# A change to a kernel

A Trainium2 kernel in raw Bass. Each change is traced through the code before it is run; then its result is given, and at the end why.

## The inputs

From the reference program:

~~~python
D_MODEL = 1024
BATCH = 1
SEQ = 512
DEPTH = 1
CHUNK = 64
HEAD_DIM = 64
SB_HEADS = 8
FOX_HEADS = 8
SB_WIDTH = SB_HEADS * HEAD_DIM
FOX_WIDTH = FOX_HEADS * HEAD_DIM
MIX_WIDTH = SB_WIDTH + FOX_WIDTH
FFN_HIDDEN = 2816
Q_BLOCK = 128
N_SUBLAYERS = 3
EPS = 1e-6
IN_COLS = 3 * SB_WIDTH + 4 * FOX_WIDTH + FOX_HEADS
kernel_name = 'hybrid_stickbreak_forgetting_macaron_block'
_drawn_inputs = setup_inputs
def setup_inputs(seed: int = 0) -> dict:
    key = jax.random.key(seed)
    ks = jax.random.split(key, 24)
    f32 = jnp.float32
    def nrm(k, shape, s):
        return jax.random.normal(k, shape, f32) * s
    def gain(k, shape):
        return 1.0 + 0.05 * jax.random.normal(k, shape, f32)
    d = D_MODEL
    return {
        'x': jax.random.normal(ks[0], (BATCH, SEQ, d), f32),
        'c': jax.random.normal(ks[1], (BATCH, d), f32),
        'w_ada': nrm(ks[2], (DEPTH, d, 3 * N_SUBLAYERS * d), 0.5 * d ** -0.5),
        'b_ada': nrm(ks[3], (DEPTH, 3 * N_SUBLAYERS * d), 0.02),
        'g_ffn1': gain(ks[4], (DEPTH, d)),
        'w_ffn1_up': nrm(ks[5], (DEPTH, d, 2 * FFN_HIDDEN), d ** -0.5),
        'w_ffn1_down': nrm(ks[6], (DEPTH, FFN_HIDDEN, d), FFN_HIDDEN ** -0.5),
        'g_mix': gain(ks[7], (DEPTH, d)),
        'w_in': nrm(ks[8], (DEPTH, d, IN_COLS), d ** -0.5),
        'b_forget': 2.0 + 0.5 * jax.random.normal(ks[9], (DEPTH, FOX_HEADS), f32),
        'g_fox_q': gain(ks[10], (DEPTH, HEAD_DIM)),
        'g_fox_k': gain(ks[11], (DEPTH, HEAD_DIM)),
        'g_sb_out': gain(ks[12], (DEPTH, SB_WIDTH)),
        'g_fox_out': gain(ks[13], (DEPTH, FOX_WIDTH)),
        'w_out': nrm(ks[14], (DEPTH, MIX_WIDTH, d), MIX_WIDTH ** -0.5),
        'g_ffn2': gain(ks[15], (DEPTH, d)),
        'w_ffn2_up': nrm(ks[16], (DEPTH, d, 2 * FFN_HIDDEN), d ** -0.5),
        'w_ffn2_down': nrm(ks[17], (DEPTH, FFN_HIDDEN, d), FFN_HIDDEN ** -0.5),
        'g_final': gain(ks[18], (d,)),
    }
def setup_inputs(seed=0):
    import zlib
    import numpy as np
    out = dict(_drawn_inputs(seed))
    spreads = {}
    factors = {'g_ffn1': 7.599,
     'g_mix': 3.992,
     'g_fox_q': 8.0,
     'g_fox_k': 8.0,
     'g_sb_out': 27.889,
     'g_fox_out': 42.478,
     'g_ffn2': 7.903}
    for name, (base, spread) in spreads.items():
        noise = np.random.default_rng([zlib.crc32(name.encode()), seed]).standard_normal(out[name].shape)
        drawn = base * np.exp(spread * noise) if base else spread * noise
        out[name] = __import__('jax').numpy.asarray(drawn.astype(out[name].dtype))
    for name, factor in factors.items():
        out[name] = (out[name] * factor).astype(out[name].dtype)
    return out
~~~

## The kernel

This version passes the check below. Parts that the changes do not touch are left out, as marked.

~~~python
from contextlib import ExitStack
import concourse.bass as bass
from concourse import mybir
ALU = mybir.AluOpType
ACT = mybir.ActivationFunctionType
F32 = mybir.dt.float32
F32R = mybir.dt.float32r
BF16 = mybir.dt.bfloat16
AX_X = mybir.AxisListType.X
EXP_LN_SET = "natural_log_exp_and_others"
P = 128
SEQ = 512
TB = SEQ // P
D = 1024
KC = D // P
FFN = 2816
FC = FFN // P
HD = 64
JOBS = 8
SBJ = 4
EPS = 1e-6
N_IDENT, N_CONSTS = 4, 15
NEG = -(2.0 ** 126)
WS = 1024
DOWN_PARTS = ((0, 8), (8, 8), (16, 6))
NAT_PARTS = ((0, 2), (2, 2), (4, 1), (5, 1)) + tuple((k, 2) for k in range(6, 22, 2))
NADA = 9 * KC
NBLOCK = 9
B_LOOP = 2
XR_BANK = (5, 6, 7, 0, 1, 2, 3, 0)
SCALE_A, SCALE_B, SHIFT_A, SHIFT_B = range(4)
UP_BLOCKS = (FC - 2) // 4
DOWN_CHUNKS = (3, 3, 2, 0)
T_UP1 = 0
T_DOWN1 = T_UP1 + 2 * FC
T_MIX = T_DOWN1 + 3 * KC
N_MIX = 4 * 2 + 2 * JOBS + (JOBS - SBJ)
T_OUT = T_MIX + N_MIX
T_UP2 = T_OUT + KC
T_DOWN2 = T_UP2 + 2 * FC
N_TILES = T_DOWN2 + 2 * len(NAT_PARTS)
RAW = 4
SPLIT = 2
UNITS = (
    ((0, 3, 0),),
    ((0, 2, 0), (0, 0, 384)),
    ((0, 1, 0), (1, 1, 256)),
    ((1, 2, 0), (1, 0, 384)),
    ((1, 3, 0),),
)
PT_BLOCKS = 13
ZERO_BLOCK = 11
def chunks():
    order = [(name[0], int(name[1])) for name in (
        "q0 k0 v0 q1 k1 q2 k2 v1 v2 q3 k3 q4 k4 q5 k5 g4 g5 v3 q6 k6 q7 k7 g6 g7").split()]
    out, tile = [], T_MIX
    for kind, n in order:
        out.append((kind, n, {"v": 0, "q": 0, "k": 1, "g": n % 2}[kind] + (6 if kind in "qk" and n <= 1 else 0), tile))
        tile += 2 if kind == "v" else 1
    assert tile == T_MIX + N_MIX
    return out
CHUNKS = chunks()
PERIOD = ("StPaamUdamvbtDTxxLxE", "SmPdaabTvtUtEamxDL")
LAG_STAT, LAG_BANK, LAG_TILE = 4, 1, 5
BEHIND = 18
def halves_due(p):
    return int(6 + 1.65 * min(p + 1, 5) + 1.55 * min(max(p - 4, 0), 20) + 0.95 * max(p - 24, 0))
def mixer_steps():
    steps, norms, chains, evacs, splits = [], [], [], [], []
    array = {"proj": 12, "out": 12, "scores": 4, "values": 4, "turn": 2}
    spent, since = [0], {}
    def emit(*step):
        steps.append(step)
        spent[0] += array.get(step[0], 0)
    def banks_of(c):
        return (0, 1) if CHUNKS[c][0] == "v" else (CHUNKS[c][2],)
    def move(force=False):
        if not chains or (chains[0][0][0] == "stat" and not force and spent[0] - since["chain"] < LAG_STAT):
            return
        stage = chains[0].pop(0)
        emit(*stage)
        since["chain"] = since[stage] = spent[0]
        if stage[0] == "scale" and norms[stage[1]][2] is not None:
            for b in banks_of(norms[stage[1]][2]):
                since[b] = spent[0]
        if not chains[0]:
            chains.pop(0)
    def tick(force=False):
        if evacs:
            for b in banks_of(evacs[0][1]):
                since[b] = spent[0]
            emit(*evacs.pop(0))
        move(force)
    def head_norm(kind, n, chunk=None):
        m = len(norms)
        norms.append((kind, n, chunk))
        chains.append([("square", m), ("stat", m), ("scale", m), ("part", m)])
    queue = [(c, part, half) for c, chunk in enumerate(CHUNKS)
             for part in range(2 if chunk[0] == "v" else 1) for half in range(2)]
    queue += [("out", n, k0) for k0 in (0, 4) for n in range(2)]
    total = len(queue)
    def unread():
        return ([c for _, c in evacs]
                + [norms[chain[0][1]][2] for chain in chains
                   if chain[0][0] != "forget" and norms[chain[0][1]][2] is not None and chain[0][0] != "part"])
    def proj(force=True):
        c, part, half = queue[0]
        if c == "out":
            job = min(half + 4, KC - 1) - 1
            ready = [m for m, norm in enumerate(norms) if norm[:2] == ("o", job) and ("part", m) in steps]
            if not ready or not force and (
                    spent[0] - since["part", ready[0]] < LAG_BANK or evacs
                    or spent[0] - since.get(("tile", T_OUT + part), -LAG_TILE) < LAG_TILE):
                return False
            while evacs:
                tick(True)
            emit("out", part, half, min(half + 4, KC - 1))
            queue.pop(0)
            return True
        kind, n, _, tile = CHUNKS[c]
        if half == 0 and not force and spent[0] - since.get(("tile", tile + part), -LAG_TILE) < LAG_TILE:
            return False
        if part == half == 0:
            if not force and (any(set(banks_of(c)) & set(banks_of(x)) for x in unread())
                              or any(spent[0] - since.get(b, -LAG_BANK) < LAG_BANK for b in banks_of(c))):
                return False
            while any(set(banks_of(c)) & set(banks_of(x)) for x in unread()):
                tick(True)
        queue.pop(0)
        emit("proj", tile + part, c, half)
        if half == 1:
            splits.append(("split", tile + part + SPLIT))
            if kind != "v" or part == 1:
                if kind in "qk" and n >= SBJ:
                    head_norm(kind, n, c)
                else:
                    evacs.append(("evac", c))
        return True
    def made_first(j):
        return ([("evac", c) for c, chunk in enumerate(CHUNKS) if chunk[0] in "qk" and chunk[1] == j < SBJ]
                + [("part", m) for m, norm in enumerate(norms) if norm[0] in "qk" and norm[1] == j])
    def split():
        for step in splits:
            emit(*step)
            since["tile", step[1]] = spent[0]
        splits.clear()
    for _ in range(4):
        proj()
    for _ in range(2):
        steps.append(evacs.pop(0))
    split()
    chains.append([("forget", n) for n in range(6)])
    for _ in range(2):
        proj()
        tick(True)
    split()
    units = [(j, u) for j in range(JOBS) for u in range(5)]
    for p, (j, u) in enumerate(units):
        before = units[p - 1] if p else None
        due = min(total, halves_due(p))
        while u == 0 and any(step in made_first(j) for step in evacs + [chain[-1] for chain in chains]):
            tick(True)
        for item in PERIOD[0 if j < SBJ else 1]:
            if item == "S":
                emit("scores", j, u)
            elif item == "P":
                emit("prep", j, u)
            elif item == "U":
                emit("sum", j, u)
            elif item == "E":
                emit("exp", j, u)
            elif item == "T" and before:
                emit("turn", *before)
            elif item == "L" and before:
                emit("unload", *before)
            elif item == "v" and u == 1 and j:
                emit("values", j - 1, 1)
                head_norm("o", j - 1)
            elif item == "v" and u == 4:
                emit("values", j, 0)
            elif item in "dD" and u == 4 and SBJ <= j + 1 < JOBS:
                emit("decay", j + 1, "dD".index(item))
            elif item == "a" and total - len(queue) < due:
                proj(total - len(queue) < due - BEHIND)
# ... lines 185 to 215 left out
STEPS, NORMS = mixer_steps()
# ... lines 217 to 219 left out
):
    ctx = ExitStack()
    with ctx:
        def sem(name):
            return ctx.enter_context(nc.semaphore(name))
        slab = ctx.enter_context(nc.sbuf_tensor("slab", [P, 207 * 256], F32))
        top = [0]
        def size(shape, dt):
            n = 2 if dt == BF16 else 4
            for s in shape[1:]:
                n *= s
            return -(-n // 32) * 32
        def at(name, shape, dt, offset):
            return nc.alloc_sbuf_tensor_at(name, shape, dt, offset=slab_base + offset)
        def keep(name, shape, dt=F32):
            t = at(name, shape, dt, top[0])
            top[0] += size(shape, dt)
            return t
# ... lines 238 to 312 left out
        bank = [ctx.enter_context(nc.psum_tensor(f"bank{i}", [P, SEQ], F32)) for i in range(8)]
# ... lines 314 to 343 left out
        g_copy, g_exp, g_ln, g_ready = sem("g_copy"), sem("g_exp"), sem("g_ln"), sem("g_ready")
        s_done, relu_done, abs_done, eneg_done, e_ready, scan_done, d_ready, p_ready_sb = (
            sem("s_done"), sem("relu_done"), sem("abs_done"), sem("eneg_done"), sem("e_ready"),
            sem("scan_done"), sem("d_ready"), sem("p_ready_sb"))
        even_scored = sem("even_scored")
# ... lines 349 to 365 left out
        def col(row, n=1):
            return vcol[:, row:row + n]
        R_BADA, R_G = 0, (NADA, NADA + KC, NADA + 2 * KC)
        R_GO = NADA + 3 * KC
        R_C = R_GO + JOBS
        R_GQ, R_GK = R_C + KC, R_C + KC + 1
        def tile8(buf, slot, k=KC):
            return buf[:, slot, 0:WS].rearrange("p (k n) -> p k n", k=KC)[:, 0:k, :]
        def tile4(buf, slot):
            return buf[:, slot, :].rearrange("p (k n) -> p k n", k=4)
        def tile2(buf, slot):
            return buf[:, slot, :].rearrange("p (k n) -> p k n", k=2)
        def turned(u):
            if u in (0, 4):
                return [(u // 4, slice(3, 13, 3), slice(0, 4))]
            if u in (1, 3):
                return [(u // 3, slice(2, 9, 3), slice(0, 3)), (u // 3, slice(0, 1), slice(3, 4))]
            return [(0, slice(1, 5, 3), slice(0, 2)), (1, slice(1, 5, 3), slice(2, 4))]
        def blocks(b, which):
            return b[:].rearrange("p (b n) -> p b n", n=P)[:, which, :]
        def landed(t, r):
            return 4 * t + 16 - 4 * r
        def norm_of(what, j):
            return [n for n, e in enumerate(NORMS) if e[0:2] == (what, j)][0]
# ... lines 390 to 405 left out
        def z_read(unit):
            return (d_ready, unit + 1) if unit < 5 * SBJ else (max_done, unit - 5 * SBJ + 1)
        def tile_used(t):
            half, n = divmod(t - T_DOWN2, len(NAT_PARTS))
            if half >= 0 and n == len(NAT_PARTS) - 1:
                return out_acc, TB * (half + 1)
            return w_used, t + 1 - max(half, 0)
        def stat_uses(until):
            n = 0
            for step in STEPS:
                n += step[0] in ("stat", "decay")
                if step == until:
                    return n
# ... lines 419 to 423 left out
            def link(ins):
                made[0] += 1
                ins.then_inc(consts, 1)
                pool.wait_ge(consts, made[0])
            def select(buf, compare, fill, base, width):
                link(g.affine_select(out=buf[:], in_=buf[:], compare_op=compare, fill=fill, base=base,
                                     pattern=[[-1, width]], channel_multiplier=1))
# ... lines 431 to 444 left out
            def repeat_k(j):
                pool.wait_ge(*k_made(j))
                g.dma_start(k_hh[j % 2][HD:P, 0, :].bitcast(F32), k_hh[j % 2][0:HD, 0, :].bitcast(F32))\
                    .then_inc(k_twice[j % 2], 16)
                g.dma_start(k_hh[j % 2][0:HD, 1, :].bitcast(F32), k_hh[j % 2][HD:P, 1, :].bitcast(F32))\
                    .then_inc(k_twice[j % 2], 16)
# ... lines 451 to 475 left out
            def load_w(t, slot, dst, src):
                sp.wait_ge(w_lo_done, t - RAW + 1)
                sp.dma_start(dst, src).then_inc(w_in_sem[slot], 16)
            def load_up(ffn, base, f, j):
                for half in range(2):
                    load_w(base + 2 * f + half, 2 * j + half, tile8(w_raw, 2 * j + half),
                           up_v[ffn][:, :, bass.ds(f * P + half * FFN, P)])
            def load_up_first(n):
                c0 = n // 2 * P + n % 2 * FFN
                sp.dma_start(tile8(w_raw, n), up_v[0][:, :, c0:c0 + P]).then_inc(w_in_sem[n], 16)
            def load_ada(block, k):
                sp.wait_ge(ada_mul, KC * block + k - 1)
                sp.dma_start(ada_w[:, k % 2, :], ada_v[:, k, bass.ds(block * D, D)]).then_inc(ada_in[k % 2], 16)
            def load_piece(p):
                c0 = (p < 2) * D + p % 2 * SEQ
                for n in range(KC // 2):
                    sp.dma_start(ada_first[:, p, 2 * n:2 * n + 2, :], ada_v[:, 2 * n:2 * n + 2, c0:c0 + SEQ])\
                      .then_inc(piece_in[p][n], 16)
# ... lines 494 to 548 left out
        def _(pe):
            mm = nc.tensor.matmul
            def three(dst, wh, wl, xh, xl, start, stop, skip=False):
                mm(dst, wh, xh, start=start, stop=False, skip_group_check=skip)
                mm(dst, wh, xl, start=False, stop=False, skip_group_check=skip)
                return mm(dst, wl, xh, start=False, stop=stop, skip_group_check=skip)
            def split_ready(t):
                pe.wait_ge(w_lo_done, t + 1)
# ... lines 557 to 570 left out
            def scale_columns(p):
                pe.wait_ge(row_kept, p + 1)
                for j in range(4):
                    last = mm(bank[7 - 3 * p][:, j:j + 1], scale_line[0:1, p, j * P:(j + 1) * P], ones[0:1, :],
                              start=True, stop=True)
                last.then_inc(ada_col, 1)
            def shift_columns(p):
                pe.wait_ge(ada_mul, KC * (p - 1))
                for j in range(4):
                    last = mm(bank[4 + p - (p % 2) * 2][:, j:j + 1], ada_acc[:, p % 2 * SEQ + j * P:p % 2 * SEQ + (j + 1) * P],
                              ones[:], start=True, stop=True)
                last.then_inc(ada_col, 1)
# ... lines 583 to 589 left out
            def warm(n, b=6):
                for _ in range(n):
                    mm(bank[b][:].rearrange("p (b n) -> p b n", n=P), ident_bf[:],
                       ident_bf[:].rearrange("p (o n) -> p o n", o=1).broadcast_to([P, 4, P]), start=True, stop=True)
# ... lines 594 to 639 left out
            def tile_chunk(base, n, k, hi2, lo2):
                hi, lo = (w_hi, w_lo) if n < SPLIT else (hi2, lo2)
                if k == 0:
                    split_ready(base + n)
                return three(bank[2 * (n % 2) + n // 2][:], tile8(hi, n % 2)[:, k, :], tile8(lo, n % 2)[:, k, :],
                             h_hi[:, k, :], h_lo[:, k, :], k == 0, k == KC - 1)
# ... lines 646 to 720 left out
            for step in STEPS:
# ... lines 722 to 765 left out
                elif kind == "scores":
# ... lines 767 to 779 left out
                    for h, i, c0 in UNITS[u]:
# ... lines 781 to 786 left out
                        if u == 2 and h == 0:
                            last.then_inc(even_scored, 1)
                            pe.wait_ge(even_scored, j + 1)
                    last.then_inc(s_done, 1)
                elif kind == "turn":
                    _, j, u = step
# ... lines 793 to 858 left out
            def start_with_x(tb, half):
                for b in range(4):
                    mm(bank[4 * half + tb][:, b * P:(b + 1) * P], xT[:, 4 * half + b, tb * P:(tb + 1) * P], ident[:],
                       start=b == 0, stop=False, skip_group_check=True)
# ... lines 863 to 899 left out
        def _(act):
# ... lines 901 to 923 left out
            def square_nat(tb):
                act.wait_ge(x_in[tb], 16)
                a((tmp_a if tb % 2 == 0 else tmp_b)[:].rearrange("p b n -> p (b n)"), x_nat[:, tb, :], ACT.Square,
                  accum_out=small[:, 16 + tb:17 + tb]).then_inc(nat_sq, 1)
            def keep_x(k):
                act.wait_ge(x_turned, k + 1)
                a(xT[:, k, :], bank[k % 4][:], ACT.Copy).then_inc(x_upd, 1)
# ... lines 931 to 945 left out
            def make_rstd(s):
                act.wait_ge(sum_done, s)
                a(rstd[:], bank[3 if s == 2 else 6][:], ACT.Ln, bias=EPS, scale=1.0 / D).then_inc(ln_done, 1)
                act.wait_ge(ln_done, s)
                a(rstd[:], rstd[:], ACT.Exp, scale=-0.5).then_inc(rstd_done, 1)
            def make_h_chunk(s, k):
                n = KC * s + k
                act.wait_ge(xn_done, n + 1)
                a(h_hi[:, k, :], tmp[:, k % 4, :], ACT.Identity,
                  bias=ada[:, 3 * KC * s + k:3 * KC * s + k + 1]).then_inc(h_hi_done, 1)
            def make_h(s):
                for k in range(KC):
                    make_h_chunk(s, k)
                    if s == 2 and k == 0:
                        split_first(T_UP2 + 3, w3_hi)
            def split_first(t, hi):
                act.wait_ge(w_in_sem[t % RAW], landed(t, t % RAW))
                a(hi[:, t % SPLIT, :], w_raw[:, t % RAW, :], ACT.Copy).then_inc(w_hi_done, 1)
            def keep_xr(k):
                act.wait_ge(xr_turned, k + 1)
                if k == 0:
                    act.wait_ge(x_turned, KC)
                a(xr[:, k, :], bank[XR_BANK[k]][:], ACT.Copy).then_inc(xr_ready, 1)
            def split_up(n):
                act.wait_ge(w_in_sem[n], 16)
                if n == 2:
                    act.wait_ge(xr_turned, KC)
                a((w_hi if n < 2 else w2_hi)[:, n % SPLIT, :], w_raw[:, n, :], ACT.Copy).then_inc(w_hi_done, 1)
            def keep_line(p):
                act.wait_ge(row_up, p + 1)
                a(scale_line[0:1, p, :], bank[4 + p][0:1, :], ACT.Copy).then_inc(row_kept, 1)
            def h_first(k):
                act.wait_ge(ada_out, 2 if k < 4 else 4)
                act.wait_ge(amp_done, 1 if k < 4 else 2)
                a(h_hi[:, k, :], xr[:, k, :], ACT.Identity, bias=ada[:, k:k + 1], scale=amp[:, k:k + 1])\
                    .then_inc(h_hi_done, 1)
            def silu_first(f):
                act.wait_ge(w_used, 2 * f + 1)
                act.wait_ge(h_done, KC)
                a(tmp_a[:, f, :], bank[f][:], ACT.Silu).then_inc(silu_done, 1)
# ... lines 986 to 999 left out
            def hidden_high(f, j, hid0):
                act.wait_ge(hid_f32, hid0 + f + 1)
                a(hid_hi[:, bass.ds(f, 1), :], tmp_b[:, j:j + 1, :], ACT.Copy).then_inc(hid_hi_done, 1)
# ... lines 1003 to 1027 left out
                        t = T_DOWN1 + 3 * j + part
                        if part == 2:
                            act.wait_ge(x_upd, n + KC + 1)
                            act.wait_ge(sq_added, n + 1)
                            a(tmp_a[:, j % 2:j % 2 + 1, :], xT[:, bass.ds(n, 1), :], ACT.Square).then_inc(sq_done, 1)
                        split_hi(12 * i + t + SPLIT, (t + SPLIT) % SPLIT, (t + SPLIT) % RAW)
            make_rstd(1)
            for k in range(KC):
                make_h_chunk(1, k)
                if k == 2:
                    t = T_MIX + 2
                    act.wait_ge(w_in_sem[t % RAW], landed(t, t % RAW))
                    act.wait_ge(ada_out, NBLOCK + 2)
                    a(w4_hi[:], w_raw[:, t % RAW, :], ACT.Copy).then_inc(w_hi_done, 1)
            f_z, f_e = ssum[0:JOBS, :], nrm[0:JOBS, :]
            stats = 0
            n_hi = 0
            gates = 0
            for step in STEPS:
                kind = step[0]
                if kind == "split":
                    if step[1] > T_MIX + 2:
                        split_hi(step[1])
                elif kind == "more":
                    act.wait_ge(s_done, 5 * JOBS)
                    split_first(T_OUT + step[1], w3_hi)
                elif kind == "forget":
                    if step[1] == 1:
                        act.wait_ge(f_sum, 2)
                        a(f_e, f_z, ACT.Abs).then_inc(f_act, 1)
                        act.wait_ge(f_act, 1)
                        a(f_e, f_e, ACT.Exp, scale=-1.0).then_inc(f_act, 1)
                    elif step[1] == 2:
                        act.wait_ge(f_act, 2)
                        a(f_e, f_e, ACT.Ln, bias=1.0).then_inc(f_act, 1)
                    elif step[1] == 4:
                        act.wait_ge(f_dve, 3)
                        act.wait_ge(mix_zero, 5)
                        a(f_cum[0:JOBS, :], f_e, ACT.Copy).then_inc(f_act, 1)
                elif kind == "evac":
                    ci = step[1]
                    what, n, b, tile = CHUNKS[ci]
                    act.wait_ge(w_used, tile + (2 if what == "v" else 1))
                    if what == "v":
                        if n >= 2:
                            act.wait_ge(pv_done, 4 * n - 4)
                        for half in range(2):
                            a(v_hi[:, n % 2, 4 * half:4 * half + 4, 0:3:2, :],
                              bank[half][:].rearrange("p (t h d) -> p t h d", h=2, d=HD), ACT.Copy)\
                                .then_inc(chunk_hi, 1)
                            n_hi += 1
                    elif what == "g":
                        act.wait_ge(g_copy, gates + 1)
                        a(sig[:, n % 2, :], sig[:, n % 2, :], ACT.Exp, scale=-1.0).then_inc(g_exp, 1)
                        act.wait_ge(g_exp, gates + 1)
                        a(sig[:, n % 2, :], sig[:, n % 2, :], ACT.Ln, bias=1.0).then_inc(g_ln, 1)
                        act.wait_ge(g_ln, gates + 1)
                        a(sig[:, n % 2, :], sig[:, n % 2, :], ACT.Exp, scale=-1.0).then_inc(g_ready, 1)
                        gates += 1
                    else:
                        if n >= 2:
                            act.wait_ge(s_done, 5 * (n - 1))
                        for h in range(2):
                            rows = slice(h * HD, (h + 1) * HD)
                            if what == "q":
                                last = a(q_st[rows, n % 2, h, :], bank[b][rows, :], ACT.Copy, scale=0.125)
                            else:
                                last = a(k_hh[n % 2][rows, h, :], bank[b][rows, :], ACT.Copy)
                        last.then_inc(chunk_hi, 1)
                        n_hi += 1
                elif kind == "square":
                    m = step[1]
                    what, n, ci = NORMS[m]
                    if what == "o":
                        act.wait_ge(pv_done, 2 * n + 2)
                    else:
                        act.wait_ge(w_used, CHUNKS[ci][3] + 1)
                    if m:
                        act.wait_ge(stat_done, stats)
                    else:
                        act.wait_ge(f_dve, 4)
                    a(ssum[:], bank[6 if what == "o" else CHUNKS[ci][2]][:], ACT.Square).then_inc(nsq_done, 1)
                elif kind == "stat":
                    m = step[1]
                    stats += 1
                    act.wait_ge(stat_done, stats)
                    if m:
                        act.wait_ge(nrm_f32, m)
                    a(rstd[:], bank[7][:], ACT.Ln, bias=EPS).then_inc(stat_read, 1)
                    act.wait_ge(stat_read, stats)
                    a(rstd[:], rstd[:], ACT.Exp, scale=-0.5).then_inc(nrstd_done, 1)
                elif kind == "part":
                    m = step[1]
                    what, n, ci = NORMS[m]
                    if what == "o":
                        if n >= SBJ:
                            act.wait_ge(nrm_gated, n - SBJ + 1)
                        else:
                            act.wait_ge(nrm_f32, m + 1)
                        a(o_hi[:, n, :], nrm[:], ACT.Copy, scale=col(R_GO + n)).then_inc(nrm_hi, 1)
                    else:
                        act.wait_ge(nrm_f32, m + 1)
                        act.wait_ge(s_done, 5 * (n - 1))
                        for h in range(2):
                            rows = slice(h * HD, (h + 1) * HD)
                            if what == "q":
                                last = a(q_st[rows, n % 2, h, :], nrm[rows, :], ACT.Copy, scale=gq8[rows, :])
                            else:
                                last = a(k_hh[n % 2][rows, h, :], nrm[rows, :], ACT.Copy, scale=col(R_GK)[rows, :])
                        last.then_inc(nrm_hi, 1)
                elif kind == "decay":
                    _, j, h = step
                    stats += 1
                    act.wait_ge(stat_done, stats)
                    if j > SBJ:
                        act.wait_ge(*z_read(5 * j - 1))
                    a(f_keys[:, h, :], bank[7][:], ACT.Copy).then_inc(stat_read, 1)
                elif kind == "prep" and step[1] < SBJ:
                    unit = 5 * step[1] + step[2]
                    buf = tmp_a[:, unit % 2, :]
                    act.wait_ge(relu_done, unit + 1)
                    if unit >= 2:
                        act.wait_ge(scan_done, unit - 1)
                    a(buf, bank[2 + unit % 2][:], ACT.Abs).then_inc(abs_done, 1)
                    act.wait_ge(abs_done, unit + 1)
                    a(buf, buf, ACT.Exp, scale=-1.0).then_inc(eneg_done, 1)
                    act.wait_ge(eneg_done, unit + 1)
                    a(buf, buf, ACT.Ln, bias=1.0).then_inc(e_ready, 1)
                elif kind == "prep":
                    _, j, u = step
                    unit = 5 * j + u
                    buf = tmp_b[:, unit % 2, :]
                    fx = unit - 5 * SBJ
                    act.wait_ge(zf_ready, fx + 1)
                    for s, (h, i, c0) in enumerate(UNITS[u]):
                        seg = buf[:, c0:c0 + (i + 1) * P]
                        last = a(seg, seg, ACT.Exp, bias=small[:, 4 * (unit % 2) + s:4 * (unit % 2) + s + 1],
                                 accum_out=small[:, 8 + 4 * (unit % 2) + s:9 + 4 * (unit % 2) + s])
                    last.then_inc(exp_done, 1)
                elif kind == "exp" and step[1] < SBJ:
                    unit = 5 * step[1] + step[2]
                    act.wait_ge(d_ready, unit + 1)
                    a(tmp_b[:, unit % 2, :], tmp_b[:, unit % 2, :], ACT.Exp).then_inc(p_ready_sb, 1)
                elif kind == "unload":
                    _, j, u = step
                    unit = 5 * j + u
                    act.wait_ge(t_done, unit + 1)
                    for h, dst, src in turned(u):
                        if j:
                            act.wait_ge(pv_done, 2 * (j - 1) + h + 1)
                        last = a(pt_hi[:, h, dst, :], blocks(bank[4 + unit % 2], src), ACT.Copy)
                    last.then_inc(pt_hi_done, 1)
            for n in range(KC):
                if n < 2:
                    split_hi(n + T_OUT + 4, used=n + T_OUT)
                elif 4 <= n < KC - 1:
                    split_hi(n + T_OUT + SPLIT)
                act.wait_ge(x_upd, n + 2 * KC + 1)
                act.wait_ge(sq_added, n + KC + 2)
                a(tmp_a[:, n % 2, :], xT[:, n, :], ACT.Square).then_inc(sq_done, 1)
            split_hi(T_UP2 + 1)
            act.wait_ge(w_used, T_OUT + 4)
            split_first(T_UP2 + 2, w3_hi)
            make_rstd(2)
            make_h(2)
            for h in range(2):
                act.wait_ge(row_done, h + 1)
                a(gate_row[:, 0, h * 512:(h + 1) * 512], bank[6 + h][:], ACT.Copy).then_inc(row_copied, 1)
            nc.scalar.preload_act_table_set("silu_and_others")
            split_hi(T_UP2 + 2 * SPLIT, used=T_UP2)
            split_hi(T_UP2 + 2 * SPLIT + 1, used=T_UP2 + 1)
            for j in range(2):
                act.wait_ge(w_used, T_UP2 + 2 * j + 1)
                a(tmp_a[:, j, :], bank[j][:], ACT.Silu).then_inc(silu_done, 1)
            for j in range(2):
                hidden_high(j, j, FC)
            with act.Fori(1, FC // 2 - 1) as i:
                for j in range(2):
                    up_chunk(T_UP2, 2 * i + j, j, FC)
            for j in range(2):
                up_chunk(T_UP2, FC - 2 + j, j, FC)
            def square_out(half, tb):
                n = TB * half + tb
                act.wait_ge(out_acc, n + 1)
                if n >= 2:
                    act.wait_ge(ssq_done, n - 1)
                a(tmp_b[:, tb % 2, :], bank[n][:], ACT.Square, accum_out=small[:, 16 + n:17 + n]).then_inc(ssq_done, 1)
            for t in range(T_DOWN2 + SPLIT, T_DOWN2 + len(NAT_PARTS) + SPLIT):
                split_hi(t)
            nc.scalar.preload_act_table_set(EXP_LN_SET)
            for tb in range(TB):
                square_out(0, tb)
            for t in range(T_DOWN2 + len(NAT_PARTS) + SPLIT, N_TILES):
                split_hi(t)
            for tb in range(TB):
                square_out(1, tb)
                act.wait_ge(ssq_done, TB + tb + 1)
                act.wait_ge(ms_done, TB)
                a(small[:, 28 + tb:29 + tb], small[:, 20 + tb:21 + tb], ACT.Ln, bias=small[:, 24 + tb:25 + tb],
                  scale=1.0 / D).then_inc(fln_done, 1)
                act.wait_ge(fln_done, tb + 1)
                a(small[:, 28 + tb:29 + tb], small[:, 28 + tb:29 + tb], ACT.Exp, scale=-0.5).then_inc(frstd_done, 1)
        @block.vector
        def _(dve):
            v = nc.vector
            def split_lo(t, slot=None, raw=None):
                s = t % SPLIT if slot is None else slot
                r = t % RAW if raw is None else raw
                dve.wait_ge(w_hi_done, t + 1)
                v.tensor_tensor(w_lo[:, s, :], w_raw[:, r, :], w_hi[:, s, :].bitcast(F32), ALU.subtract)\
                    .then_inc(w_lo_done, 1)
            v.memset(vecs[:], 0.0).then_inc(vec_zero, 1)
            v.memset(wf[:].bitcast(F32), 0.0).then_inc(wf_zero, 1)
            def ada_product(k, source, products):
                if k == 0:
                    ins = v.tensor_scalar(ada_acc[:], source, cond[:, 0:1], None, ALU.mult)
                else:
                    dve.wait_ge(ada_mul, products)
                    ins = v.scalar_tensor_tensor(ada_acc[:], source, cond[:, k:k + 1], ada_acc[:], ALU.mult, ALU.add)
                ins.then_inc(ada_mul, 1)
            def piece_product(p, k):
                c0 = p % 2 * SEQ
                if k % 2 == 0:
                    dve.wait_ge(piece_in[p][k // 2], 16)
                if k == 0:
                    ins = v.tensor_scalar(ada_acc[:, c0:c0 + SEQ], ada_first[:, p, 0, :], cond[:, 0:1], None, ALU.mult)
                else:
                    dve.wait_ge(ada_mul, KC * (p - 2) + k)
                    ins = v.scalar_tensor_tensor(ada_acc[:, c0:c0 + SEQ], ada_first[:, p, k, :], cond[:, k:k + 1],
                                                 ada_acc[:, c0:c0 + SEQ], ALU.mult, ALU.add)
                ins.then_inc(ada_mul, 1)
            def piece_sum(order, c0, b):
                dve.wait_ge(ada_col, order)
                v.tensor_tensor(ada[:, c0:c0 + 4], bank[b][:, 0:4], vcol[:, c0:c0 + 4], ALU.add).then_inc(ada_out, 1)
            def first_amp(half):
                dve.wait_ge(ada_out, half + 2)
                v.scalar_tensor_tensor(amp[:, 4 * half:4 * half + 4], ada[:, KC + 4 * half:KC + 4 * half + 4], 1.0,
                                       vcol[:, R_G[0] + 4 * half:R_G[0] + 4 * half + 4], ALU.add, ALU.mult)\
                    .then_inc(amp_done, 1)
            def block_product(block, k):
                dve.wait_ge(ada_in[k % 2], 64 * block + 16 * (k // 2) - 112)
                ada_product(k, ada_w[:, k % 2, :], KC * block + k)
# ... lines 1270 to 1277 left out
            def coefficients(s):
                dve.wait_ge(ada_out, 3 * s + 4)
                v.scalar_tensor_tensor(amp[:], ada[:, (3 * s + 1) * KC:(3 * s + 2) * KC], 1.0, col(R_G[s], KC),
                                       ALU.add, ALU.mult).then_inc(coef, 1)
                dve.wait_ge(coef, s)
            def x_normed(s, k):
                n = KC * s + k
                if k >= 4:
                    dve.wait_ge(h_done, n - 3)
                v.scalar_tensor_tensor(tmp[:, k % 4, :], xT[:, k, :], amp[:, k:k + 1], rstd[:], ALU.mult, ALU.mult)\
                    .then_inc(xn_done, 1)
            def h_low(n):
                s, k = divmod(n, KC)
                dve.wait_ge(h_hi_done, n + 1)
                v.scalar_tensor_tensor(h_lo[:, k, :], tmp[:, k % 4, :], ada[:, 3 * KC * s + k:3 * KC * s + k + 1],
                                       h_hi[:, k, :].bitcast(F32), ALU.add, ALU.subtract).then_inc(h_done, 1)
            def split_first_lo(t, hi, lo):
                dve.wait_ge(w_hi_done, t + 1)
                v.tensor_tensor(lo[:, t % SPLIT, :], w_raw[:, t % RAW, :], hi[:, t % SPLIT, :].bitcast(F32),
                                ALU.subtract)\
                    .then_inc(w_lo_done, 1)
# ... lines 1299 to 1311 left out
            def split_up(n):
                dve.wait_ge(w_hi_done, n + 1)
                hi, lo = (w_hi, w_lo) if n < 2 else (w2_hi, w2_lo)
                v.tensor_tensor(lo[:, n % SPLIT, :], w_raw[:, n, :], hi[:, n % SPLIT, :].bitcast(F32), ALU.subtract)\
                    .then_inc(w_lo_done, 1)
# ... lines 1317 to 1322 left out
            def h_low_first(k):
                dve.wait_ge(h_hi_done, k + 1)
                dve.wait_ge(xn_done, k + 1)
                v.tensor_tensor(h_lo[:, k, :], tmp[:, k % 4, :], h_hi[:, k, :].bitcast(F32), ALU.subtract)\
                    .then_inc(h_done, 1)
            def hidden_first(f):
                dve.wait_ge(silu_done, f + 1)
                dve.wait_ge(w_used, 2 * f + 2)
                v.tensor_tensor(tmp_b[:, f, :], tmp_a[:, f, :], bank[2 + f][:], ALU.mult).then_inc(hid_f32, 1)
            def hidden_low(f, j, hid0):
                dve.wait_ge(hid_hi_done, hid0 + f + 1)
                v.tensor_tensor(hid_lo[:, bass.ds(f, 1), :], tmp_b[:, j:j + 1, :],
                                hid_hi[:, bass.ds(f, 1), :].bitcast(F32), ALU.subtract).then_inc(hid_done, 1)
# ... lines 1336 to 1412 left out
            def add_squares(s, n, j):
                dve.wait_ge(sq_zero, s)
                dve.wait_ge(sq_done, n + KC * (s - 1))
                dve.wait_ge(sq_added, n + 1 + (KC + 1) * (s - 1))
                v.tensor_tensor(ssum[:], ssum[:], tmp_a[:, (j + 1) % 2, :], ALU.add).then_inc(sq_added, 1)
# ... lines 1418 to 1434 left out
                        if part == 0:
                            add_squares(1, n, j)
                        if part < DOWN_CHUNKS[j]:
                            block_product(i + B_LOOP + UP_BLOCKS, sum(DOWN_CHUNKS[:j]) + part)
                        if j == 3 and part == 1:
                            ada_sum(i + B_LOOP + UP_BLOCKS, i + 5 + UP_BLOCKS)
                        if part == 2:
                            dve.wait_ge(w_used, 12 * i + T_DOWN1 + 3 * j + 3)
                            v.scalar_tensor_tensor(xT[:, bass.ds(n, 1), :],
                                                   bank[j % 2][:].rearrange("p (o s) -> p o s", o=1),
                                                   gate[:, bass.ds(n, 1)], xT[:, bass.ds(n, 1), :], ALU.mult, ALU.add)\
                                .then_inc(x_upd, 1)
                        split_lo(12 * i + t + SPLIT, (t + SPLIT) % SPLIT, (t + SPLIT) % RAW)
            coefficients(1)
            normed(1)
            f_z, f_e = ssum[0:JOBS, :], nrm[0:JOBS, :]
            n_hi = 0
            for step in STEPS:
                kind = step[0]
                if kind == "split":
                    if step[1] > T_MIX + 2:
                        split_lo(step[1])
                elif kind == "more":
                    split_first_lo(T_OUT + step[1], w3_hi, w3_lo)
                    if step[1] == 2:
                        v.tensor_copy(gate[:], ada[:, 5 * KC:6 * KC]).then_inc(gacc_done, 1)
                        dve.wait_ge(gacc_done, 2)
                        dve.wait_ge(max_done, 5 * (JOBS - SBJ))
                        for k in range(KC):
                            v.tensor_scalar(diag[:, k, :], ident[:], ada[:, 8 * KC + k:8 * KC + k + 1], 0.5,
                                            ALU.mult, ALU.mult).then_inc(diag_done, 1)
                elif kind == "forget":
                    if step[1] == 0:
                        dve.wait_ge(f_logit, 1)
                        dve.wait_ge(fbias_in, 16)
                        v.tensor_scalar(f_z, bank[5][0:JOBS, :], b_f[:], None, ALU.add).then_inc(f_sum, 1)
                        dve.wait_ge(f_sum, 1)
                        v.tensor_tensor(f_z, bank[5][32:32 + JOBS, :], f_z, ALU.add).then_inc(f_sum, 1)
                    elif step[1] == 3:
                        dve.wait_ge(f_act, 3)
                        v.tensor_scalar(f_z, f_z, 0.0, None, ALU.min).then_inc(f_dve, 1)
                        dve.wait_ge(f_dve, 1)
                        v.tensor_scalar(gq8[:], col(R_GQ), 0.125, None, ALU.mult).then_inc(f_dve, 1)
                        v.tensor_tensor_scan(f_e, f_z, f_e, 0.0, ALU.add, ALU.subtract).then_inc(f_dve, 1)
                    elif step[1] == 5:
                        dve.wait_ge(mix_zero, 5)
                        dve.wait_ge(f_dve, 3)
                        dve.wait_ge(f_act, 4)
                        v.tensor_tensor(f_cum[32:32 + JOBS, :], f_e, f_cum[0:JOBS, :].bitcast(F32), ALU.subtract)\
                            .then_inc(f_dve, 1)
                elif kind == "evac":
                    ci = step[1]
                    what, n, b, tile = CHUNKS[ci]
                    if what == "v":
                        for half in range(2):
                            n_hi += 1
                            dve.wait_ge(chunk_hi, n_hi)
                            dst = (n % 2, slice(4 * half, 4 * half + 4), slice(0, 3, 2))
                            v.tensor_tensor(v_lo[:, dst[0], dst[1], dst[2], :],
                                            bank[half][:].rearrange("p (t h d) -> p t h d", h=2, d=HD),
                                            v_hi[:, dst[0], dst[1], dst[2], :].bitcast(F32), ALU.subtract)\
                                .then_inc(v_ready, 1)
                    elif what == "g":
                        dve.wait_ge(w_used, tile + 1)
                        if n >= SBJ + 2:
                            dve.wait_ge(nrm_gated, n - SBJ - 1)
                        v.tensor_scalar(sig[:, n % 2, :], bank[b][:], -80.0, None, ALU.max).then_inc(g_copy, 1)
                    else:
                        n_hi += 1
                        dve.wait_ge(chunk_hi, n_hi)
                        for h in range(2):
                            rows, other = slice(h * HD, (h + 1) * HD), slice((1 - h) * HD, (2 - h) * HD)
                            if what == "q":
                                last = v.scalar_tensor_tensor(q_st[other, n % 2, h, :], bank[b][rows, :], 0.125,
                                                              q_st[rows, n % 2, h, :].bitcast(F32),
                                                              ALU.mult, ALU.subtract)
                            else:
                                last = v.tensor_tensor(k_l[n % 2][rows, h, :], bank[b][rows, :],
                                                       k_hh[n % 2][rows, h, :].bitcast(F32), ALU.subtract)
                        last.then_inc(qk_ready, 1)
                elif kind == "scale":
                    m = step[1]
                    what, n, ci = NORMS[m]
                    dve.wait_ge(nrstd_done, m + 1)
                    if m:
                        dve.wait_ge(nrm_lo, m)
                    else:
                        dve.wait_ge(f_dve, 4)
                    src = bank[6 if what == "o" else CHUNKS[ci][2]]
                    v.tensor_tensor(nrm[:], src[:], rstd[:], ALU.mult).then_inc(nrm_f32, 1)
                    dve.wait_ge(nrm_f32, m + 1)
                    if what == "o":
                        if n >= SBJ:
                            dve.wait_ge(g_ready, n - SBJ + 1)
                            v.tensor_tensor(nrm[:], nrm[:], sig[:, n % 2, :], ALU.mult).then_inc(nrm_gated, 1)
                            dve.wait_ge(nrm_gated, n - SBJ + 1)
                elif kind == "part":
                    m = step[1]
                    what, n, ci = NORMS[m]
                    if what == "o":
                        dve.wait_ge(nrm_hi, m + 1)
                        v.scalar_tensor_tensor(o_lo[:, n, :], nrm[:], col(R_GO + n), o_hi[:, n, :].bitcast(F32),
                                               ALU.mult, ALU.subtract).then_inc(nrm_lo, 1)
                    else:
                        dve.wait_ge(nrm_hi, m + 1)
                        for h in range(2):
                            rows, other = slice(h * HD, (h + 1) * HD), slice((1 - h) * HD, (2 - h) * HD)
                            if what == "q":
                                last = v.scalar_tensor_tensor(q_st[other, n % 2, h, :], nrm[rows, :], gq8[rows, :],
                                                              q_st[rows, n % 2, h, :].bitcast(F32),
                                                              ALU.mult, ALU.subtract)
                            else:
                                last = v.scalar_tensor_tensor(k_l[n % 2][rows, h, :], nrm[rows, :], col(R_GK)[rows, :],
                                                              k_hh[n % 2][rows, h, :].bitcast(F32),
                                                              ALU.mult, ALU.subtract)
                        last.then_inc(nrm_lo, 1)
                elif kind == "prep":
                    _, j, u = step
                    unit = 5 * j + u
                    zb, buf = bank[2 + unit % 2], tmp_b[:, unit % 2, :]
                    dve.wait_ge(s_done, unit + 1)
                    if unit >= 2:
                        dve.wait_ge(t_done, unit - 1)
                    if j < SBJ:
                        v.tensor_scalar(buf, zb[:], 0.0, None, ALU.max).then_inc(relu_done, 1)
                    else:
                        fx = unit - 5 * SBJ
                        if u == 0:
                            dve.wait_ge(stat_read, stat_uses(("decay", j, 1)))
                        if fx >= 2:
                            dve.wait_ge(exp_done, fx - 1)
                        s0 = 4 * (unit % 2)
                        for s, (h, i, c0) in enumerate(UNITS[u]):
                            n = (i + 1) * P
                            last = v.tensor_tensor_reduce(
                                out=buf[:, c0:c0 + n], in0=zb[:, c0:c0 + n], in1=f_keys[:, h, 0:n], scale=1.0,
                                scalar=-3.0e38, op0=ALU.subtract, op1=ALU.max, accum_out=small[:, s0 + s:s0 + s + 1])
                        last.then_inc(max_done, 1)
                        dve.wait_ge(max_done, fx + 1)
                        ns = len(UNITS[u])
                        v.tensor_scalar(small[:, s0:s0 + ns], small[:, s0:s0 + ns], -1.0, None, ALU.mult)\
                            .then_inc(zf_ready, 1)
                elif kind == "sum" and step[1] < SBJ:
                    _, j, u = step
                    unit = 5 * j + u
                    zb, buf = bank[2 + unit % 2], tmp_b[:, unit % 2, :]
                    dve.wait_ge(relu_done, unit + 1)
                    dve.wait_ge(e_ready, unit + 1)
                    for h, i, c0 in UNITS[u]:
                        n = (i + 1) * P
                        back = slice(c0 + n - 1, c0 - 1 if c0 else None, -1)
                        last = v.tensor_tensor_scan(buf[:, back], tmp_a[:, unit % 2, back], buf[:, back],
                                                    0.0, ALU.add, ALU.add)
                    last.then_inc(scan_done, 1)
                    dve.wait_ge(scan_done, unit + 1)
                    v.tensor_tensor(buf, zb[:], buf, ALU.subtract).then_inc(d_ready, 1)
                elif kind == "sum":
                    _, j, u = step
                    unit = 5 * j + u
                    fx = unit - 5 * SBJ
                    buf, s0, ns = tmp_b[:, unit % 2, :], 8 + 4 * (unit % 2), len(UNITS[u])
                    dve.wait_ge(exp_done, fx + 1)
                    v.reciprocal(small[:, s0:s0 + ns], small[:, s0:s0 + ns]).then_inc(inv_done, 1)
                    dve.wait_ge(inv_done, fx + 1)
                    for s, (h, i, c0) in enumerate(UNITS[u]):
                        seg = buf[:, c0:c0 + (i + 1) * P]
                        last = v.tensor_scalar(seg, seg, small[:, s0 + s:s0 + s + 1], None, ALU.mult)
                    last.then_inc(p_ready_fx, 1)
                elif kind == "unload":
                    _, j, u = step
                    unit = 5 * j + u
                    dve.wait_ge(pt_hi_done, unit + 1)
                    for h, dst, src in turned(u):
                        last = v.tensor_tensor(pt_lo[:, h, dst, :], blocks(bank[4 + unit % 2], src),
                                               pt_hi[:, h, dst, :].bitcast(F32), ALU.subtract)
                    last.then_inc(pt_ready, 1)
            start_squares(2)
            for n in range(KC):
                if n >= 4:
                    add_squares(2, n, n % 2)
                if 4 <= n < KC - 1:
                    split_lo(n + T_OUT + SPLIT)
                dve.wait_ge(w_used, n + T_OUT + 1)
                v.scalar_tensor_tensor(xT[:, n, :], bank[n if n < 4 else n % 2][:], gate[:, n:n + 1], xT[:, n, :],
                                       ALU.mult, ALU.add).then_inc(x_upd, 1)
                if n < 2:
                    split_lo(n + T_OUT + 4)
                if n < 4:
                    add_squares(2, n, n % 2)
            split_lo(T_UP2 + 1)
            split_first_lo(T_UP2 + 2, w3_hi, w3_lo)
            coefficients(2)
            normed(2)
            split_lo(T_UP2 + 2 * SPLIT)
            split_lo(T_UP2 + 2 * SPLIT + 1)
            for j in range(2):
                hidden(T_UP2, j, j, FC, True)
            for j in range(2):
                hidden_low(j, j, FC)
            with dve.Fori(1, FC // 2) as i:
                for j in range(2):
                    f = 2 * i + j
                    for half in range(2):
                        split_lo(T_UP2 + 2 * f + half + SPLIT, half, (2 * j + half + SPLIT) % RAW)
                    hidden(T_UP2, f, j, FC)
                    hidden_low(f, j, FC)
            for t in range(T_DOWN2 + SPLIT, T_DOWN2 + len(NAT_PARTS) + SPLIT):
                split_lo(t)
            for tb in range(TB):
                dve.wait_ge(ssq_done, tb + 1)
                v.tensor_scalar(small[:, 24 + tb:25 + tb], small[:, 16 + tb:17 + tb], 1.0 / D, EPS, ALU.mult, ALU.add)\
                    .then_inc(ms_done, 1)
            for t in range(T_DOWN2 + len(NAT_PARTS) + SPLIT, N_TILES):
                split_lo(t)
            dve.wait_ge(gfin_in, 32)
            for tb in range(TB):
                dve.wait_ge(frstd_done, tb + 1)
                for half in range(2):
                    cols = slice(half * 512, (half + 1) * 512)
                    v.scalar_tensor_tensor(y[:, tb, cols], bank[TB * half + tb][:], small[:, 28 + tb:29 + tb],
                                           gfin_row[:, cols], ALU.mult, ALU.mult).then_inc((y_half, y_done)[half], 1)
_INS = ["x", "c", "w_ada", "b_ada", "g_ffn1", "w_ffn1_up", "w_ffn1_down", "g_mix", "w_in", "b_forget", "g_fox_q",
        "g_fox_k", "g_sb_out", "g_fox_out", "w_out", "g_ffn2", "w_ffn2_up", "w_ffn2_down", "g_final"]
_OUTS = [((1, SEQ, D), "float32")]
def kernel(**inputs):
    import numpy as _np
    import concourse.bacc as _bacc
    from concourse import mybir as _mybir
    from concourse.bass_utils import run_bass_kernel_spmd as _run
    nc = _bacc.Bacc("TRN2", target_bir_lowering=False, num_devices=1)
    arrays, args = {}, []
    for name in _INS:
        a = _np.ascontiguousarray(inputs[name])
        arrays[f"in_{name}_dram"] = a
        args.append(nc.dram_tensor(f"in_{name}_dram", a.shape, _mybir.dt.from_np(a.dtype), kind="ExternalInput").ap())
    for i, (shape, dtype) in enumerate(_OUTS):
        dt = _mybir.dt.from_np(_np.dtype(dtype))
        args.append(nc.dram_tensor(f"out_{i}_dram", shape, dt, kind="ExternalOutput").ap())
    hybrid_block_kernel(nc, *args)
    r = _run(nc, [arrays], core_ids=[0])
    return r.results[0]["out_0_dram"]
~~~

## The check

Each version is built for the chip and then run in the instruction-level simulator with its race detector on. The run must end, and the outputs must be finite and agree with the reference within bounds. A version can fail by a data race, a semaphore race, a deadlock, NaN or inf, wrong values, a read of memory that it has not written, or a refusal by the build. The simulator fills memory that was never written with NaN and refuses most reads of bytes that still belong to an earlier tile. The race detector takes semaphore waits and drains, with what follows from them, as order. Queue order serves between TensorE's matmuls and transposes, except in the row-tile case below; on another engine it does not order a compute instruction's write after an earlier compute instruction's read, whatever the distance. It also counts as data races, when nothing orders them, two engines on one PSUM bank and 32-partition quadrant, reads included; two matmuls from different row tiles of one tiling mode into one bank and quadrant; and two Pool instructions in which different Q7 cores both read or both write the same 16 partitions, the cores being counted from each operand's start partition. A wait on an engine's compute instruction covers its earlier compute instructions. Most reads of SBUF or PSUM bytes last written under another tensor's name are refused, padding included.

## Change 1, to the kernel above

~~~diff
--- before.py
+++ after.py
@@ -61,7 +61,7 @@
     return out
 CHUNKS = chunks()
 PERIOD = ("StPaamUdamvbtDTxxLxE", "SmPdaabTvtUtEamxDL")
-LAG_STAT, LAG_BANK, LAG_TILE = 4, 1, 5
+LAG_STAT, LAG_BANK, LAG_TILE = 12, 1, 5
 BEHIND = 18
 def halves_due(p):
     return int(6 + 1.65 * min(p + 1, 5) + 1.55 * min(max(p - 4, 0), 20) + 0.95 * max(p - 24, 0))
@@ -1145,7 +1145,7 @@
                 elif kind == "prep" and step[1] < SBJ:
                     unit = 5 * step[1] + step[2]
                     buf = tmp_a[:, unit % 2, :]
-                    act.wait_ge(relu_done, unit + 1)
+                    act.wait_ge(s_done, unit + 1)
                     if unit >= 2:
                         act.wait_ge(scan_done, unit - 1)
                     a(buf, bank[2 + unit % 2][:], ACT.Abs).then_inc(abs_done, 1)
~~~

### Trace

1. The diff has two hunks.
- Hunk 1: `LAG_STAT` goes from 4 to 12. It is used in `move` inside `mixer_steps`, so it touches the order of `STEPS`, which TensorE, ScalarE and VectorE replay. The "stat" steps touch `bank[7]`, `rstd`, `ssum`, `stat_done`, `stat_read`, `nrstd_done`.
- Hunk 2: in ScalarE's "prep" for `step[1] < SBJ`, `act.wait_ge(relu_done, unit + 1)` becomes `act.wait_ge(s_done, unit + 1)`. It touches `bank[2 + unit % 2]`, `tmp_a[:, unit % 2, :]`, `relu_done`, `s_done`.

2. Hunk 1, the gate. `move` returns early when `chains[0][0][0] == "stat" and not force and spent[0] - since["chain"] < LAG_STAT`. A "proj" step adds 12 to `spent`, "scores" and "values" add 4, "turn" adds 2. A stat step now waits for 12 units of array work after its square, where 4 sufficed. The order inside a chain stays square, stat, scale, part, since `stage = chains[0].pop(0)`, and chains stay first in, first out.

3. Can a later stat let a consumer precede its producer in `STEPS`? Three printed guards apply. A projection into an unread bank is held by `while any(set(banks_of(c)) & set(banks_of(x)) for x in unread()): tick(True)`. The first scores of a job are held by `while u == 0 and any(step in made_first(j) ...): tick(True)`. The "out" steps return False on `not ready`. The "o" norms read `bank[6]`, and `unread()` skips them because their chunk is None. Whether "values" j,0 could be emitted before the scale of "o" j-1 depends on where the items of `PERIOD` call `move`. Those lines of `mixer_steps`, and TensorE's waits for "values", are left out, so this stays undecided.

4. Counters under reordering. ScalarE counts `stats` while walking `STEPS`, with `stats += 1` at "stat" and "decay". `stat_uses` counts the same two kinds over the same list. The two agree in any order, so no printed constant is broken by hunk 1.

5. Hunk 2, the value. TensorE ends each "scores" step with `last.then_inc(s_done, 1)`. Unit 0 brings `s_done` to 1, unit 9 to 10, unit 19 (j=3, u=4) to 20. The wait `s_done >= unit + 1` is reachable: "S" comes before "P" in `"StPaamUdamvbtDTxxLxE"`, and VectorE waits on that same value. ScalarE's read follows the matmul writes, and this hunk adds no deadlock.

6. The write to `tmp_a[:, unit % 2, :]`. The earlier reader is the scan of unit-2, covered by `act.wait_ge(scan_done, unit - 1)`, which is kept. For unit 2 that is `scan_done >= 1`, the scan of unit 0. That access remains ordered.

7. The two readers of the score bank. VectorE's prep runs `dve.wait_ge(s_done, unit + 1)`, for unit >= 2 `dve.wait_ge(t_done, unit - 1)`, then `v.tensor_scalar(buf, zb[:], 0.0, None, ALU.max).then_inc(relu_done, 1)` with `zb = bank[2 + unit % 2]`. ScalarE runs `a(buf, bank[2 + unit % 2][:], ACT.Abs)`. Both read all 128 partitions and 512 columns of one bank. The old `relu_done` wait put the Abs after the max. Does anything else order the pair?

8. Unit 0, bank 2. ScalarE's only wait in the step is `s_done >= 1`. Its earlier waits on VectorE semaphores belong to steps emitted before this prep, so they cover VectorE instructions ahead of the max, not the max. In the other direction, VectorE's max waits only on `s_done >= 1`. Its wait on `e_ready >= 1` sits in the later "sum" step, after the max is issued. Neither read is ordered against the other.

9. Middle and last trips. Unit 9, bank 3: ScalarE waits `s_done >= 10` and `scan_done >= 8`, which is the scan of unit 7 and covers max 7, not max 9. VectorE waits `s_done >= 10`, `t_done >= 8`. Unit 19, bank 3: `s_done >= 20`, `scan_done >= 18`, the same gap. `s_done` cannot imply `relu_done >= unit + 1`, because the max itself waits for that `s_done` value.

10. The Trainium skill, "PSUM — Partial Sum Buffer", states that two engines on one bank and quadrant collide, a ScalarE read with a VectorE read included. The check counts such a pair as a data race, so steps 8 and 9 lead to a failure.

11. Which comes first? Chains with "stat" arise from `head_norm`: "o" norms from job 1, and q/k chunks with n >= 4, the first being halves 23 and 24 of the queue. At p=0, `halves_due(0) = int(7.65) = 7`. No stat step exists before unit 0's prep, so hunk 1 leaves the schedule up to there unchanged.

12. Weighing. The unordered ScalarE and VectorE reads of `bank[2]` at unit 0 are present on every schedule and come early in the mixer. Trouble from `LAG_STAT` is only possible, rests on unprinted lines, and would arise later. The forecast is a PSUM bank conflict reported as a data race.

Verdict before the run: it fails with a data race (chance of passing: 4 in 100).

### Result

The version failed with a data race.

~~~text
PsumBankConflict: PSUM bank conflict (core 0): DVE READ(bank2) and the earlier Activation READ(bank2) both use PSUM bank 2, partitions 0-31, and nothing orders them: the earlier instruction is Activation instruction #188 and engine DVE is only synchronized with Activation instructions through #186.
Prior Instruction I-5031 : ACT Activation wait:S[s_done]>=1 out=[dt.float32@tmp_a_69_set:[[1024, 128], [1, 512]]] in=[dt.float32@bank2_set:[[512, 128], [1, 512]], 0, 1, 0] func=ActivationFunctionType.Abs  update:S[abs_done]++1
Current Instruction I-6647 : DVE TensorScalarPtr wait:S[s_done]>=1 out=[dt.float32@tmp_b_70_set:[[1024, 128], [1, 512]]] in=[dt.float32@bank2_set:[[512, 128], [1, 512]], 0] op0=AluOpType.max reverse0=False op1=AluOpType.bypass reverse1=False apply_transpose=False is_tensor_scalar_addr=False is_scalar_tensor_tensor=False is_tensor_tensor_scan=False negate_second_output=False  update:S[relu_done]++1
~~~

## Trying a fix

Steps 7 and 8 found it: Activation #188, the unit 0 Abs, and VectorE's max both wait only for `s_done` >= 1 and read bank 2; VectorE is synchronized through #186. The max needs `abs_done`, so Abs keeps its new, earlier wait.

~~~diff
--- before.py
+++ after.py
@@ -1557,4 +1557,5 @@
                         dve.wait_ge(t_done, unit - 1)
                     if j < SBJ:
+                        dve.wait_ge(abs_done, unit + 1)
                         v.tensor_scalar(buf, zb[:], 0.0, None, ALU.max).then_inc(relu_done, 1)
                     else:
~~~

The max now follows the Abs of its own unit on either score bank. The Abs waits only for `s_done` and an earlier scan, so no cycle appears, and ScalarE's own wait on `abs_done` orders the next increment after the counted ones. The later subtraction already follows `e_ready`. Orders that the old `relu_done` wait gave by the way, and `LAG_STAT` of 12 with its left-out lines, remain the risk, but a modest one. Chance of passing: 84 in 100.

The patched version passed the check.

The pass bears out the pair and its cure: the patch puts the two reads in a real order, in the reverse of the original, and the patched version was not run on a chip. ScalarE's Abs keeps its `s_done` wait, so that part of the change stands; what is given up is that VectorE's max may start without waiting for the Abs. `LAG_STAT` = 12 was not run with the old `relu_done` wait, so its pass is shown only together with this patch.

## Why change 1 failed

The rule is in the check and in the Trainium skill, "PSUM — Partial Sum Buffer": two engines must not use one bank and quadrant at once, reads against reads included. Before the change the `relu_done` wait put the Abs after the max; after it, the scores' `s_done` released both reads and nothing else ordered them. A chip would be harmed when the reads overlap: that page reports `PSUM_COLLISION`, status 1004, and mostly wrong data for colliding readers (not run for this kernel).

The trace in hindsight. The forecast was right. Step 8 decided it, and step 10 supplied the rule. Step 11 has a false count: each v chunk takes four halves of the queue, so q4, the first q/k chunk with n >= 4, is halves 29 and 30, not 23 and 24; its conclusion stands, since both lie beyond the 7 due at p=0. Step 8's "only wait in the step" holds only ahead of the Abs, because the step later waits on `abs_done` and `eneg_done`, which ScalarE itself raises. Step 3 left open, for want of the left-out lines of `mixer_steps`, whether `LAG_STAT` = 12 misorders "values" against an "o" norm. The patched version keeps that value with `PERIOD` as printed and passes, so no such fault showed under the check. The trace named no second fault, and the run of the patched version showed none.

To carry over. When a wait on another engine's semaphore is swapped for a wait on the producer's semaphore before a PSUM read, check whether the old wait was what kept a ScalarE read and a VectorE read of the same bank and quadrant apart. Two accesses by different engines to one bank and quadrant, reads included, with no order between them count as a conflict, whatever released them; either order of two reads removes it.
